# A change to a kernel

A Trainium2 kernel in raw Bass for eight cores. Each change is traced through the code before it is run; then its result is given, and at the end why.

## The inputs

From the reference program:

~~~python
D_MODEL = 1024
BATCH = 8
SEQ = 2048
DEPTH = 2
MIX_WIDTH = D_MODEL // 2
RET_HEADS = 4
RET_V_DIM = MIX_WIDTH // RET_HEADS
RET_QK_DIM = RET_V_DIM // 2
RET_CHUNK = 128
SC_WIDTH = MIX_WIDTH
SC_KERNEL = 3
CF_WIDTH = MIX_WIDTH
CF_KERNEL = 31
N_BRANCH = 3
D_FF = int(round(8 * D_MODEL / 3 / 256)) * 256
FFN_KERNEL = 3
ROPE_BASE = 10000.0
EPS = 1e-6
IN_SIZES = [RET_HEADS * RET_QK_DIM, RET_HEADS * RET_QK_DIM, MIX_WIDTH, MIX_WIDTH,
            SC_WIDTH, SC_WIDTH, SC_WIDTH, CF_WIDTH, CF_WIDTH, N_BRANCH * D_MODEL]
IN_WIDTH = sum(IN_SIZES)
def setup_inputs(seed: int = 0) -> dict:
    key = jax.random.key(seed)
    ks = jax.random.split(key, 20)
    f32 = jnp.float32
    def w(k, shape, fan_in):
        return jax.random.normal(k, shape, f32) * (fan_in ** -0.5)
    def gain(k, shape):
        return 1.0 + 0.02 * jax.random.normal(k, shape, f32)
    def small(k, shape):
        return 0.01 * jax.random.normal(k, shape, f32)
    L = DEPTH
    return {
        "x": jax.random.normal(ks[0], (BATCH, SEQ, D_MODEL), f32),
        "norm_mix_pre": gain(ks[1], (L, D_MODEL)),
        "norm_mix_post": gain(ks[2], (L, D_MODEL)),
        "norm_ffn_pre": gain(ks[3], (L, D_MODEL)),
        "norm_ffn_post": gain(ks[4], (L, D_MODEL)),
        "w_in": w(ks[5], (L, D_MODEL, IN_WIDTH), D_MODEL),
        "w_ret_out": w(ks[6], (L, MIX_WIDTH, D_MODEL), MIX_WIDTH),
        "sc_conv_w": w(ks[7], (L, SC_KERNEL, SC_WIDTH), SC_KERNEL),
        "w_sc_out": w(ks[8], (L, SC_WIDTH, D_MODEL), SC_WIDTH),
        "cf_conv_w": w(ks[9], (L, CF_KERNEL, CF_WIDTH), CF_KERNEL),
        "cf_conv_b": small(ks[10], (L, CF_WIDTH)),
        "cf_ln_g": gain(ks[11], (L, CF_WIDTH)),
        "cf_ln_b": small(ks[12], (L, CF_WIDTH)),
        "w_cf_out": w(ks[13], (L, CF_WIDTH, D_MODEL), CF_WIDTH),
        "w_o": w(ks[14], (L, D_MODEL, D_MODEL), D_MODEL),
        "w_up": w(ks[15], (L, D_MODEL, 2 * D_FF), D_MODEL),
        "ffn_conv_w": w(ks[16], (L, FFN_KERNEL, 2 * D_FF), FFN_KERNEL),
        "w_down": w(ks[17], (L, D_FF, D_MODEL), D_FF),
    }
~~~

## The kernel

This version passes the check below. Parts that the changes do not touch are left out, as marked.

~~~python
import numpy as np
import concourse.bass as bass
import concourse.mybir as mybir
from concourse.bass_utils import run_bass_kernel_spmd
F32 = mybir.dt.float32
BF16 = mybir.dt.bfloat16
AF = mybir.ActivationFunctionType
ALU = mybir.AluOpType
D = 1024
SEQ = 2048
NL = 2
NFF = 22
# ... lines 13 to 18 stand in the diff
NCST = 1186
def _blk(w):
    K, n = w.shape
# ... lines 22 to 32 left out
    for name, kc, n in blocks:
# ... lines 34 to 67 left out
    for name, kc, n in blocks:
# ... lines 69 to 71 left out
def prep_pv(inp, l):
    pv = np.zeros((128, NPV), np.float32)
# ... lines 74 to 113 left out
class Sem:
    def __init__(self, nc, name):
        self.name = name
        self.h = nc.alloc_semaphore(name=name)
        self.n = 0
        self.at = {}
    def inc(self, key, by=1):
        self.n += by
        self.at[key] = self.n
        return by
    def note(self, key):
        self.at[key] = self.n
    def count(self, key):
        return self.at.get(key, 0)
class Sketch:
    def wait_ge(self, *a):
        return self
    def then_inc(self, *a):
        return self
# ... lines 133 to 140 left out
    def wait_ge(self, sem, key):
        v = sem.count(key)
        if self.past.get(sem.name, 0) < v:
            self.past[sem.name] = v
            self.e.wait_ge(sem.h, v)
class Banks:
    def __init__(self, first):
        self.first = first
        self.at = {}
# ... lines 150 to 154 left out
    def take(self, key, sem, freed_key, n=1, at=None):
        if at is None:
            if n == 2:
                self.g += self.g % 2
            at = self.g % self.size
            self.g += n
        free = self.freed[at:at + n]
        self.freed[at:at + n] = [(sem, freed_key)] * n
        self.at[key] = at
        return at, (free[0] if n == 1 else free)
def build():
# ... lines 166 to 169 left out
    pv_d = nc.dram_tensor("pv", [128, NL, NPV], F32, kind="ExternalInput").ap()
# ... lines 171 to 174 left out
    X = nc.alloc_sbuf_tensor("X", [128, 8, D], F32)
    HT = nc.alloc_sbuf_tensor("HT", [128, 8, 1024], BF16)
    RING = nc.alloc_sbuf_tensor("RING", [128, RING_B // 2], BF16)
    CST = nc.alloc_sbuf_tensor("CST", [128, NCST], F32)
    PV = nc.alloc_sbuf_tensor("PVt", [128, NL, NPV], F32)
    GPOST = nc.alloc_sbuf_tensor("GPOST", [128, D], F32)
    GPRE = nc.alloc_sbuf_tensor("GPRE", [128, D], F32)
# ... lines 182 to 188 stand in the diff
    HC = nc.alloc_sbuf_tensor("HC", [128, 2, NFF, 2], F32)
    HCT = nc.alloc_sbuf_tensor("HCT", [128, 2, NFF], F32)
    SM = nc.alloc_sbuf_tensor("SMALL", [128, 64], F32)
    NRM = nc.alloc_sbuf_tensor("NRM", [128, 4, 8], F32)
    HALF = nc.alloc_sbuf_tensor("HALF", [128, 4], F32)
    PS = nc.alloc_psum_tensor("PS", [128, 8, 512], F32)
    ARENA = nc.alloc_sbuf_tensor("arena", [128, 105 * 512], BF16)
    def place(kb, shape, dtype):
        n = int(np.prod(shape))
        o = int(kb * 512)
        a = ARENA[:, o:o + n * (2 if dtype == F32 else 1)]
        if dtype == F32:
            a = a.bitcast(F32)
        if len(shape) == 1:
            return a
        if len(shape) == 2:
            return a.rearrange("p (a b) -> p a b", a=shape[0])
        return a.rearrange("p (a b c) -> p a b c", a=shape[0], b=shape[1])
# ... lines 207 to 213 stand in the diff
    ON, AA = [place(60 + 2 * i, [512], F32) for i in range(2)], [place(64 + i, [512], BF16) for i in range(2)]
    PJ, BJ = [place(66 + 3 * i, [1026], BF16) for i in range(2)], [place(72 + 2 * i, [1024], BF16) for i in range(2)]
    DGS = [place(76 + i, [3, 128], BF16) for i in range(2)]
    G, CB = place(78, [4, 1056], BF16), [place(24 + 2 * j, [1024], BF16) for j in range(4)]
# ... lines 218 to 224 left out
    WD, ACTT = place(0, [NFF, 1024], BF16), place(44, [NFF, 1024], BF16)
    ACC = [[place(88 + 8 * i + 4 * gv, [1024], F32) for gv in range(2)] for i in range(2)]
    PN = {"f": [place(76 + 4 * i, [1024], F32) for i in range(2)], "m": [place(88 + 4 * i, [1024], F32) for i in range(2)]}
    HN = {"f": [place(84 + 2 * i, [1024], BF16) for i in range(2)], "m": [place(96 + 2 * i, [1024], BF16) for i in range(2)]}
    SQ = {"f": [place(72 + 2 * i, [1024], BF16) for i in range(2)], "m": [place(100 + 2 * i, [1024], BF16) for i in range(2)]}
# ... lines 230 to 232 left out
    NS = 4
    stream = [(s, name) for s in range(NS) for name, _, _ in blocks if not name.startswith("wd")]
    block_no = {b: i for i, b in enumerate(stream)}
    lies, over = [], []
# ... lines 237 to 242 left out
        over.append(max([j for j in range(i) if lies[j][0] < top + size and lies[j][1] > top], default=-1))
# ... lines 244 to 249 left out
    with nc.cleanup_on_exit():
        id_in, cst_in, pv_in, wd_in = Sem(nc, "id_in"), Sem(nc, "cst_in"), Sem(nc, "pv_in"), Sem(nc, "wd_in")
        gpost_in, gpre_in = Sem(nc, "gpost_in"), Sem(nc, "gpre_in")
        x_in = [Sem(nc, "x_in%d" % i) for i in range(8)]
        rope_in = [Sem(nc, "rope_in%d" % i) for i in range(2)]
# ... lines 255 to 260 stand in the diff
        ln_pool, ln_act, mrg_act, post_act, up_act = Sem(nc, "ln_pool"), Sem(nc, "ln_act"), Sem(nc, "mrg_act"), Sem(nc, "post_act"), Sem(nc, "up_act")
        cst_dve = Sem(nc, "cst_dve")
        pre_dve, qk_dve, ret_dve, sc_dve = Sem(nc, "pre_dve"), Sem(nc, "qk_dve"), Sem(nc, "ret_dve"), Sem(nc, "sc_dve")
# ... lines 264 to 270 stand in the diff
                pre_pool, post_pool, ret_pool, up_pool, ln_pool]
        banks = Banks((cst_in, "none"))
        def bank(key):
            return PS[:, banks.at[key], :]
# ... lines 275 to 281 left out
        HS = [0, 2, 1, 3]
        def tensor_prog(pe):
            def block_ready(s, name):
                i = block_no[(s, name)]
                pe.wait_ge(ring_in[i % 8], i)
            def ht_ready(s, sub, t):
                pe.wait_ge(pre_act, (s, sub, t, "ht"))
            def transposes(s, sub, t, spare=None):
                k = (s, sub, t)
                if spare is None:
                    b, free = banks.take(("tr",) + k, pre_act, k + ("ht",))
                    pe.wait_ge(*free)
                else:
                    banks.at[("tr",) + k] = spare
                pe.wait_ge(pre_dve, k + ("hn",))
                for kc in range(8):
                    tr = pe.e.transpose(out=bank_w(("tr",) + k)[:, kc * 128:(kc + 1) * 128], in_=HN[sub][t % 2][:, kc * 128:(kc + 1) * 128],
                                        identity=IDB[:])
                tr.then_inc(pre_mm.h, pre_mm.inc(k))
            def qk(s, which, pt):
                W = ring(s, which)
                block_ready(s, which)
                ht_ready(s, "m", pt * 4 + 3)
                key = (s, which, pt)
                b, free = banks.take(("qk",) + key, qk_act, key, 2)
                for f in free:
                    pe.wait_ge(*f)
                for c in range(2):
                    for kc in range(8):
                        t = pe.e.matmul(PS[:, b + c, :], lhsT=W[:, kc, c * 128:(c + 1) * 128],
                                        rhs=HT[:, kc, pt * 512:(pt + 1) * 512], start=kc == 0, stop=kc == 7)
                t.then_inc(qk_mm.h, qk_mm.inc(key))
                if pt == 1:
                    qk_mm.note(("block", block_no[(s, which)]))
            def ret_vg(s, i):
                tok = slice(i * 128, (i + 1) * 128)
# ... lines 318 to 325 left out
                t.then_inc(ret_mm.h, ret_mm.inc(k + ("v",)))
# ... lines 327 to 331 left out
                t.then_inc(ret_mm.h, ret_mm.inc(k + ("g",)))
            def ret_scores(s, i):
                tok = slice(i * 128, (i + 1) * 128)
# ... lines 335 to 337 left out
                pe.wait_ge(qk_dve, (s, "rope", "k", i // 4))
                for c in range(2):
                    t = pe.e.transpose(out=bank_b(("kt",) + k)[:, c * 128:(c + 1) * 128], in_=KT[:, c, tok], identity=IDB[:])
                t.then_inc(ret_mm.h, ret_mm.inc(k + ("kt",)))
# ... lines 342 to 344 left out
                pe.wait_ge(qk_dve, (s, "rope", "q", i // 4))
                for h in range(4):
                    o = HS[h]
                    rows = slice((h % 2) * 64, (h % 2) * 64 + 64)
                    t = pe.e.matmul(bank(("s%d" % (o // 2),) + k)[:, (o % 2) * 128:(o % 2) * 128 + 128],
                                    lhsT=KT[rows, h // 2, tok], rhs=QT[rows, h // 2, tok], start=True, stop=True)
                t.then_inc(ret_mm.h, ret_mm.inc(k + ("s",)))
            def ret_out(s, i):
                l, hf = s % 2, s // 2
                n = hf * 8 + i
                tok = slice(i * 128, (i + 1) * 128)
                k = (s, i)
                for ab in range(2):
                    b, free = banks.take(("o%d" % ab,) + k, ret_act, k + ("on",), at=6 + ab)
                    pe.wait_ge(*free)
                pe.wait_ge(ret_act, k + ("v",))
                pe.wait_ge(ret_dve, k + ("sm1",))
# ... lines 362 to 375 stand in the diff
                    pe.wait_ge(*free)
                    pe.wait_ge(ret_dve, k + ("kz",))
# ... lines 378 to 380 left out
                    t.then_inc(ret_mm.h, ret_mm.inc(k + ("kv",)))
            def ret_tail(s, i):
# ... lines 383 to 385 left out
                pe.wait_ge(ret_dve, k + ("aa",))
                for k4 in range(4):
                    t = pe.e.transpose(out=bank_b(("at",) + k)[:, k4 * 128:(k4 + 1) * 128],
                                       in_=AA[i % 2][:, k4 * 128:(k4 + 1) * 128], identity=IDB[:])
# ... lines 390 to 396 stand in the diff
                        cf_front(s, 0, 1)
                        qk(s, "k", 1)
# ... lines 399 to 443 left out
                    sc_tail(s, j)
                sc_mm.note(("end", s))
            def cf_front(s, j, pt):
                W = ring(s, "cf%d" % j)
                block_ready(s, "cf%d" % j)
                for c in range(2):
                    key = (s, j, pt, c)
                    b, free = banks.take(("cf",) + key, cf_dve, (s, j, pt))
                    if c == 1:
                        banks.freed[b] = (cf_act, key)
                    pe.wait_ge(*free)
                    for kc in range(8):
                        t = pe.e.matmul(PS[:, b, :], lhsT=W[:, kc, c * 128:(c + 1) * 128],
                                        rhs=HT[:, kc, pt * 512:(pt + 1) * 512], start=kc == 0, stop=kc == 7)
                    t.then_inc(cf_mm.h, cf_mm.inc(key))
                if pt == 1:
                    cf_mm.note(("block", block_no[(s, "cf%d" % j)]))
            def cf_conv(s, j):
                for pt in range(2):
# ... lines 463 to 465 left out
                    pe.wait_ge(sh_in[j], s)
# ... lines 467 to 531 left out
            def up(s):
                def take(j):
                    at = []
                    for gv in range(2):
                        b, free = banks.take(("up", s, j, gv), up_dve, (s, j, gv), 2)
                        for f in free:
                            pe.wait_ge(*f)
                        at.append(b)
                    return at
                def half(at, j, gv, pt):
                    W = ring(s, "up%d" % j)
                    for kc in range(8):
                        u = pe.e.matmul(PS[:, at[gv] + pt, :], lhsT=W[:, kc, gv * 128:(gv + 1) * 128],
                                        rhs=HT[:, kc, pt * 512:(pt + 1) * 512], start=kc == 0, stop=kc == 7)
                    if pt == 1:
# ... lines 547 to 559 stand in the diff
                transposes(s, "f", late[1], spare[1])
                half(at[1], 1, 1, 0)
                ht_ready(s, "f", late[0])
# ... lines 563 to 573 left out
            def down(s):
                for t in range(8):
                    k = (s + 1, "m", t)
# ... lines 577 to 588 stand in the diff
                y_mm.note(("down", s))
            pe.wait_ge(cst_dve, "idb")
            for t in range(4):
                transposes(0, "m", t)
            for s in range(NS):
# ... lines 594 to 600 stand in the diff
                sc(s)
                merge(s)
                wo(s)
                up(s)
                down(s)
        def scalar_prog(act):
            def square_y(k):
# ... lines 608 to 613 stand in the diff
                s, sub, t = k
                if s in (0, 2) and sub == "m":
# ... lines 616 to 623 stand in the diff
                act.wait_ge(pre_mm, k)
                act.e.activation(out=HT[:, :, t * 128:(t + 1) * 128], in_=bank_w(("tr",) + k).rearrange("p (a b) -> p a b", b=128),
                                 func=AF.Copy).then_inc(pre_act.h, pre_act.inc(k + ("ht",)))
            def boundary(s, sub, lag):
                for t in range(8):
                    square_y((s, sub, t))
                    if s < NS:
                        if t >= 1:
                            square_x((s, sub, t - 1))
                        if t >= lag:
                            evict((s, sub, t - lag))
                if s < NS:
                    square_x((s, sub, 7))
# ... lines 637 to 652 stand in the diff
                act.wait_ge(ret_mm, (s, i - 2, "kv"))
                act.e.activation(out=VB[i % 2], in_=bank(("v",) + k), func=AF.Copy).then_inc(ret_act.h, ret_act.inc(k + ("v",)))
                act.wait_ge(ret_mm, k + ("g",))
                act.wait_ge(ret_dve, (s, i - 2, "aa"))
                act.e.activation(out=SG[i % 2], in_=bank(("g",) + k), func=AF.Silu).then_inc(ret_act.h, ret_act.inc(k + ("g",)))
            def ret_norm(s, i):
# ... lines 659 to 667 stand in the diff
                k = (s, i)
                act.wait_ge(ret_mm, k + ("at",))
                act.e.activation(out=ART[:, :, i * 128:(i + 1) * 128], in_=bank_b(("at",) + k).rearrange("p (k n) -> p k n", n=128),
                                 func=AF.Copy).then_inc(ret_act.h, ret_act.inc(k + ("art",)))
# ... lines 672 to 682 left out
            def cf_front(s, j, pt):
                key = (s, j, pt, 1)
                act.wait_ge(cf_mm, key)
                if j > 0:
                    act.wait_ge(cf_dve, (s, j - 1, pt))
                act.e.activation(out=SB[pt], in_=bank(("cf",) + key), func=AF.Tanh, scale=0.5).then_inc(cf_act.h, cf_act.inc(key))
# ... lines 689 to 694 stand in the diff
                    act.wait_ge(cf_mm, key + ("u",))
                    act.e.activation(out=CB[j][:, sl], in_=bank(("cf",) + key + ("u",)), func=AF.Identity, bias=bias
                                     ).then_inc(cf_act.h, cf_act.inc(key + ("cb",)))
                    act.e.activation(out=CSQ[j][:, sl], in_=bank(("cf",) + key + ("u",)), func=AF.Square, bias=bias
                                     ).then_inc(cf_act.h, cf_act.inc(key + ("csq",)))
            def ln_mean(s):
                act.wait_ge(ln_mm, (s, "m"))
                act.e.activation(out=MU, in_=pair(("ln", s, "m")), func=AF.Copy).then_inc(ln_act.h, ln_act.inc((s, "mu")))
                act.e.activation(out=RSTD, in_=pair(("ln", s, "m")), func=AF.Square).then_inc(ln_act.h, ln_act.inc((s, "msq")))
            def ln_root(s):
# ... lines 705 to 707 left out
                act.e.activation(out=RSTD, in_=RSTD, func=AF.Exp, scale=-0.5).then_inc(ln_act.h, ln_act.inc((s, "rstd")))
# ... lines 709 to 713 left out
            def merge(s):
                for f in range(8):
                    for pt in range(2):
                        for br in range(3):
# ... lines 718 to 720 left out
                            act.e.activation(out=SGM[br], in_=bank(("mg",) + key), func=AF.Tanh, scale=0.5).then_inc(mrg_act.h, mrg_act.inc(key))
            def up(s):
                l, hf = s % 2, s // 2
                for j in range(NFF):
                    for gv, col in ((0, PV_FGW), (1, PV_FVW)):
                        key = (s, j, gv)
                        act.wait_ge(up_mm, key)
                        act.wait_ge(up_pool, (s, j - 2))
# ... lines 729 to 734 left out
                    act.e.activation(out=ACC[j % 2][0], in_=ACC[j % 2][0], func=AF.Silu).then_inc(up_act.h, up_act.inc((s, j, "s")))
            for t in range(8):
                square_x((0, "m", t))
# ... lines 738 to 757 stand in the diff
                        cf_front(s, (i + 1) // 2, (i + 1) % 2)
                    elif i == 7:
                        cf_conv(s, 0)
# ... lines 761 to 778 left out
        def vector_prog(dve):
            def post_gain(k):
                s, sub, t = k
                dve.wait_ge(gpost_in, (s, sub))
                dve.wait_ge(y_mm, k)
                dve.wait_ge(post_act, k)
                dve.e.tensor_tensor(out=PN[sub][t % 2], in0=pair(("y",) + k), in1=GPOST[:], op=ALU.mult
                                    ).then_inc(post_dve.h, post_dve.inc(k + ("t",)))
            def post_add(k):
                s, sub, t = k
                dve.wait_ge(post_pool, k)
                dve.wait_ge(post_dve, k + ("t",))
                dve.e.scalar_tensor_tensor(out=X[:, t, :], in0=PN[sub][t % 2], scalar=NRM[:, 1, t:t + 1], in1=X[:, t, :],
                                           op0=ALU.mult, op1=ALU.add).then_inc(post_dve.h, post_dve.inc(k + ("x",)))
            def pre(k):
# ... lines 794 to 799 stand in the diff
                for t in range(8):
                    post_gain((s, sub, t))
                    post_add((s, sub, t))
                    if s < NS and t >= 1:
                        pre((s, sub, t - 1))
                if s < NS:
# ... lines 806 to 826 stand in the diff
                    xi = CST[:, C_XI:C_XI + 256].rearrange("p (c n) -> p c n", n=128)
                    dve.e.tensor_tensor(out=QXT[:, :, cols].rearrange("p c (r n) -> p c r n", n=128),
                                        in0=QT[:, :, cols].rearrange("p c (r n) -> p c r n", n=128),
                                        in1=xi.unsqueeze(2).to_broadcast([128, 2, 4, 128]), op=ALU.mult
                                        ).then_inc(qk_dve.h, qk_dve.inc((s, "qx", pt)))
            def ret_front(s, i):
# ... lines 833 to 835 left out
                dve.wait_ge(ret_mm, k + ("kt",))
                dve.wait_ge(ret_mm, (s, i - 2, "kv"))
                dve.e.tensor_tensor(out=KZ[i % 2], in0=bank_b(("kt",) + k)[:, 0:256], in1=zsfull, op=ALU.mult
                                    ).then_inc(ret_dve.h, ret_dve.inc(k + ("kz",)))
                dve.wait_ge(ret_mm, k + ("s",))
                dve.wait_ge(ret_mm, (s, i - 2, "o"))
                for ab in range(2):
                    dve.e.tensor_tensor(out=SMK[i % 2][:, ab * 256:(ab + 1) * 256], in0=bank(("s%d" % ab,) + k)[:, 0:256],
                                        in1=dmask[:, ab * 256:(ab + 1) * 256], op=ALU.mult
                                        ).then_inc(ret_dve.h, ret_dve.inc(k + ("sm%d" % ab,)))
            def ret_state(s, i):
# ... lines 847 to 852 stand in the diff
                        dve.wait_ge(ret_dve, ("state", s))
                    else:
                        dve.wait_ge(ret_dve, (s, i - 1, "rb"))
                    for p in range(2):
                        for jj in range(2):
                            rows = slice(jj * 64, (jj + 1) * 64)
                            t = dve.e.scalar_tensor_tensor(
                                out=RS[rows, l, p, :], in0=RS[rows, l, p, :], scalar=CST[rows, C_GC + p:C_GC + p + 1],
                                in1=bank(("kv",) + k)[rows, p * 256 + jj * 128:p * 256 + (jj + 1) * 128], op0=ALU.mult, op1=ALU.add)
# ... lines 862 to 879 stand in the diff
                dve.wait_ge(ret_dve, k + ("mv",))
                dve.wait_ge(ret_pool, k + ("rstd",))
                dve.e.scalar_tensor_tensor(out=SM[:, 12:16], in0=mv3[:, :, 0], scalar=-1.0, in1=SM[:, 4:8], op0=ALU.mult, op1=ALU.mult
                                           ).then_inc(ret_dve.h, ret_dve.inc(k + ("nmr",)))
                dve.wait_ge(ret_act, k + ("on",))
                dve.wait_ge(ret_act, k + ("g",))
                dve.wait_ge(ret_mm, (s, i - 2, "at"))
                dve.e.tensor_tensor(out=AA[i % 2], in0=ON[i % 2], in1=SG[i % 2], op=ALU.mult).then_inc(ret_dve.h, ret_dve.inc(k + ("aa",)))
# ... lines 888 to 915 left out
            def cf_taps(s):
                l = s % 2
                dve.wait_ge(cf_mm, (s - 1, 3, 1, "u"))
                dve.wait_ge(qk_dve, (s, "rope", "q", 1))
# ... lines 920 to 924 left out
            def cf_front(s, j, pt):
                l, hf = s % 2, s // 2
                if pt == 0:
                    dve.e.memset(G[:, j, 1054:1056], 0.0)
                    if hf == 0:
                        dve.e.memset(G[:, j, 0:30], 0.0)
                    else:
                        dve.e.tensor_copy(out=G[:, j, 0:30], in_=GH[:, l, j, :])
                key = (s, j, pt)
                dve.wait_ge(cf_mm, key + (0,))
                dve.wait_ge(cf_act, key + (1,))
                dve.e.scalar_tensor_tensor(out=G[:, j, 30 + pt * 512:30 + (pt + 1) * 512], in0=SB[pt], scalar=1.0, in1=bank(("cf",) + key + (0,)),
                                           op0=ALU.add, op1=ALU.mult).then_inc(cf_dve.h, cf_dve.inc(key))
                if pt == 1:
                    dve.wait_ge(cf_dve, (s, j, 1))
                    dve.e.tensor_copy(out=GH[:, l, j, :], in_=G[:, j, 1024:1054]).then_inc(cf_dve.h, cf_dve.inc((s, j, "gh")))
# ... lines 941 to 968 left out
            def halos(s):
# ... lines 970 to 972 left out
                dve.wait_ge(up_act, (s - 2, NFF - 1, 1))
# ... lines 974 to 981 left out
            def up(s):
# ... lines 983 to 986 left out
                for j in range(NFF):
                    for gv, col in ((0, PV_FGW), (1, PV_FVW)):
# ... lines 989 to 992 left out
                        dve.e.scalar_tensor_tensor(out=acc[:, 1:1024], in0=u[:, 0:1023], scalar=PV[:, l, c + 1:c + 2], in1=acc[:, 1:1024],
                                                   op0=ALU.mult, op1=ALU.add).then_inc(up_dve.h, up_dve.inc(key + (1,)))
# ... lines 995 to 1004 left out
            dve.e.memset(RB[:], 0.0).then_inc(ret_dve.h, ret_dve.inc(("state", 0)))
            ret_dve.note(("state", 1))
            dve.wait_ge(id_in, "id")
# ... lines 1008 to 1011 left out
            dve.wait_ge(cst_in, "cst")
            for s in range(NS):
# ... lines 1014 to 1036 stand in the diff
                            dve.wait_ge(pv_in, "pv")
                    elif i == 2:
                        cf_taps(s)
# ... lines 1040 to 1051 left out
        def pool_prog(pool):
            loaded = [0]
# ... lines 1054 to 1068 left out
            def load(i):
                s, name = stream[i]
                o, kc, n = offs[name]
                lo, hi = lies[i]
                if over[i] >= 0:
                    pool.wait_ge(*used(over[i]))
                if i >= 8:
                    pool.wait_ge(*used(i - 8))
# ... lines 1077 to 1086 stand in the diff
                pool.e.tensor_tensor(out=dst, in0=dst, in1=HALF[:, 0:n], op=ALU.pow).then_inc(sem.h, sem.inc(key))
            def root_y(k):
                t = k[2]
                pool.wait_ge(post_act, k)
                root(NRM[:, 1, t:t + 1], NRM[:, 0, t:t + 1], 1, post_pool, k, 4 * EPS if k[1] == "f" else EPS)
            def root_x(k):
                t = k[2]
                pool.wait_ge(pre_act, k + ("ss",))
                root(NRM[:, 3, t:t + 1], NRM[:, 2, t:t + 1], 1, pre_pool, k)
            def boundary(s, sub):
                for t in range(8):
                    root_y((s, sub, t))
                    if s < NS and t >= 1:
                        root_x((s, sub, t - 1))
                if s < NS:
                    root_x((s, sub, 7))
# ... lines 1103 to 1111 stand in the diff
                for i in range(8):
                    if i == 1:
                        load_after(block_no[(s, "k")])
                    elif i == 2:
                        load_after(block_no[(s, "q")])
                    pool.wait_ge(ret_dve, (s, i, "mv"))
# ... lines 1118 to 1120 left out
                for j in range(4):
# ... lines 1122 to 1124 left out
                    pool.e.tensor_tensor(out=LNT[j % 2], in0=LNT[j % 2], in1=RSTD, op=ALU.mult).then_inc(ln_pool.h, ln_pool.inc((s, j)))
                for f in range(8):
                    load_after(block_no[(s, "gb%d" % f)])
                boundary(s, "f")
                load_after(block_no[(s, "wo1")])
# ... lines 1130 to 1137 stand in the diff
                                         in_=wst_d[s % 2, :, o:o + 2048].rearrange("p (a b) -> p a b", b=512)
                                         ).then_inc(wd_in.h, wd_in.inc((s, c), 16))
                    pool.wait_ge(up_act, (s, j, "s"))
                    pool.wait_ge(up_dve, (s, j, 1))
                    pool.e.tensor_tensor(out=ACTT[:, j, :], in0=ACC[j % 2][1], in1=ACC[j % 2][0], op=ALU.mult
                                         ).then_inc(up_pool.h, up_pool.inc((s, j)))
                load_after(block_no[(s, "up%d" % (NFF - 1))])
                boundary(s + 1, "m")
        def sync_prog(sp):
            def x_load(s, t):
                n = s // 2 * 8 + t
                sp.e.dma_start(out=X[:, t, :], in_=x_d[n * 128:(n + 1) * 128, :]).then_inc(x_in[t].h, x_in[t].inc(s, 16))
            def gains(s, sub):
                if sub == "f":
                    sp.e.dma_start(out=GPOST[:], in_=gbc_d[s % 2, 1]).then_inc(gpost_in.h, gpost_in.inc((s, sub), 16))
                    sp.e.dma_start(out=GPRE[:], in_=gbc_d[s % 2, 2]).then_inc(gpre_in.h, gpre_in.inc((s, sub), 16))
                    return
                if s > 0:
                    sp.e.dma_start(out=GPOST[:], in_=gbc_d[(s - 1) % 2, 3]).then_inc(gpost_in.h, gpost_in.inc((s, sub), 16))
                if s < NS:
                    sp.e.dma_start(out=GPRE[:], in_=gbc_d[s % 2, 0]).then_inc(gpre_in.h, gpre_in.inc((s, sub), 16))
            def rope(s, pt):
                c = s // 2 * 1024 + pt * 512
                sp.e.dma_start(out=ROPE[pt], in_=rope_d[:, :, c:c + 512].rearrange("t p n -> p t n")
                               ).then_inc(rope_in[pt].h, rope_in[pt].inc(s, 16))
            x_load(0, 0)
            gains(0, "m")
            sp.e.dma_start(out=ident_f, in_=cst_d[:, C_ID:C_ID + 128]).then_inc(id_in.h, id_in.inc("id", 16))
            for t in range(1, 4):
                x_load(0, t)
            rope(0, 0)
            for t in range(4, 8):
                x_load(0, t)
# ... lines 1171 to 1177 stand in the diff
                    sp.wait_ge(cf_dve, (s, j, "gh"))
                    for d in range(4):
                        for c in range(4):
                            sp.e.dma_start(out=SH[j][d * 32:(d + 1) * 32, c, :], in_=G[c * 32:(c + 1) * 32, j, d:d + 1052]
                                           ).then_inc(sh_in[j].h, sh_in[j].inc(s, 16))
                sp.wait_ge(pre_dve, (s, "f", 7, "hn"))
                gains(s + 1, "m")
                if s % 2 == 1:
                    for t in range(8):
                        n = s // 2 * 8 + t
                        sp.wait_ge(post_dve, (s + 1, "m", t, "x"))
                        sp.e.dma_start(out=out_d[n * 128:(n + 1) * 128, :], in_=X[:, t, :]).then_inc(out_sent[t].h, out_sent[t].inc(s, 16))
                        if s + 1 < NS:
                            sp.wait_ge(out_sent[t], s)
                            x_load(s + 1, t)
                if s + 1 < NS:
                    sp.wait_ge(y_mm, ("down", s))
                    rope(s + 1, 0)
                    rope(s + 1, 1)
            for t in range(8):
                sp.wait_ge(out_sent[t], NS - 1)
        for prog in (tensor_prog, scalar_prog, vector_prog, pool_prog, sync_prog):
            prog(Eng(Sketch()))
        for s in sems:
# ... lines 1202 to 1222 left out
def kernel(**inputs):
# ... lines 1224 to 1226 left out
    pv = np.ascontiguousarray(np.stack([prep_pv(inputs, l) for l in range(NL)], axis=1))
# ... lines 1228 to 1236 left out
~~~

## The check

Each version is built for the chip and then run in the instruction-level simulator with its race detector on. The run must end, and the outputs must be finite and agree with the reference within bounds. A version can fail by a data race, a semaphore race, a deadlock, NaN or inf, wrong values, a read of memory that it has not written, or a refusal by the build. The simulator fills memory that was never written with NaN and refuses most reads of bytes that still belong to an earlier tile.

## Change 1, to the kernel above

~~~diff
--- before.py
+++ after.py
@@ -13,6 +13,7 @@
 EPS = 1e-6
 RING_B = 32 * 1024
 LAG = {"m": 3, "f": 2}
+WD_AT = (1, 2, 4, 6, 7, 9, 11, 12, 14, 16, 17)
 PV_MIXPRE, PV_FFNPRE, PV_SCW, PV_CFW, PV_CFB, PV_LNG, PV_LNB, PV_FGW, PV_FVW = 0, 8, 16, 28, 156, 160, 164, 168, 234
 NPV = 300
 C_ID, C_DM, C_XI, C_ZS, C_GC, C_DL = 0, 128, 640, 896, 1152, 1154
@@ -182,7 +183,7 @@
     IDB = nc.alloc_sbuf_tensor("IDB", [128, 128], BF16)
     ONEC = nc.alloc_sbuf_tensor("ONEC", [128, 128], BF16)
     RS = nc.alloc_sbuf_tensor("RS", [128, NL, 2, 128], F32)
-    RB = nc.alloc_sbuf_tensor("RB", [128, NL, 2, 128], BF16)
+    RB = nc.alloc_sbuf_tensor("RB", [128, NL, 2, 256], BF16)
     PH = nc.alloc_sbuf_tensor("PH", [128, NL, 4, 2], BF16)
     GH = nc.alloc_sbuf_tensor("GH", [128, NL, 4, 30], BF16)
     FH = nc.alloc_sbuf_tensor("FH", [128, NL, 2, NFF, 2], F32)
@@ -207,7 +208,7 @@
     ART, AST, ACFT = place(0, [4, 1024], BF16), place(8, [4, 1024], BF16), place(16, [4, 1024], BF16)
     QT, KT, QXT = place(24, [2, 1024], BF16), place(28, [2, 1024], BF16), place(32, [2, 1024], BF16)
     ROPE = [place(66, [2, 512], F32), place(36, [2, 512], F32)]
-    T1, PQ = [place(40 + 4 * i, [2, 512], F32) for i in range(2)], [place(8 + 4 * i, [2, 512], F32) for i in range(2)]
+    PR, PX = [place(40 + 4 * i, [2, 512], F32) for i in range(2)], [place(8 + 4 * i, [2, 512], F32) for i in range(2)]
     CX, SB = [place(48 + 2 * i, [512], F32) for i in range(2)], [place(48 + 2 * i, [512], F32) for i in range(2)]
     VB, SG = [place(52 + i, [512], BF16) for i in range(2)], [place(54 + i, [512], BF16) for i in range(2)]
     KZ, SMK = [place(56 + i, [256], BF16) for i in range(2)], [place(58 + i, [512], BF16) for i in range(2)]
@@ -255,6 +256,7 @@
         ring_in = [Sem(nc, "ring_in%d" % i) for i in range(8)]
         out_sent = [Sem(nc, "out_sent%d" % i) for i in range(8)]
         sh_in = [Sem(nc, "sh_in%d" % i) for i in range(4)]
+        px_in = [Sem(nc, "px_in%d" % i) for i in range(2)]
         pre_mm, qk_mm, ret_mm, sc_mm = Sem(nc, "pre_mm"), Sem(nc, "qk_mm"), Sem(nc, "ret_mm"), Sem(nc, "sc_mm")
         cf_mm, ln_mm, mrg_mm, y_mm, up_mm = Sem(nc, "cf_mm"), Sem(nc, "ln_mm"), Sem(nc, "mrg_mm"), Sem(nc, "y_mm"), Sem(nc, "up_mm")
         pre_act, qk_act, ret_act, sc_act, cf_act = Sem(nc, "pre_act"), Sem(nc, "qk_act"), Sem(nc, "ret_act"), Sem(nc, "sc_act"), Sem(nc, "cf_act")
@@ -264,7 +266,7 @@
         cf_dve, ln_dve, mrg_dve, post_dve = Sem(nc, "cf_dve"), Sem(nc, "ln_dve"), Sem(nc, "mrg_dve"), Sem(nc, "post_dve")
         up_dve = Sem(nc, "up_dve")
         pre_pool, post_pool, ret_pool, up_pool = Sem(nc, "pre_pool"), Sem(nc, "post_pool"), Sem(nc, "ret_pool"), Sem(nc, "up_pool")
-        sems = [id_in, cst_in, pv_in, wd_in, gpost_in, gpre_in, *x_in, *rope_in, *ring_in, *out_sent, *sh_in,
+        sems = [id_in, cst_in, pv_in, wd_in, gpost_in, gpre_in, *x_in, *rope_in, *ring_in, *out_sent, *sh_in, *px_in,
                 pre_mm, qk_mm, ret_mm, sc_mm, cf_mm, ln_mm, mrg_mm, y_mm, up_mm,
                 pre_act, qk_act, ret_act, sc_act, cf_act, ln_act, mrg_act, post_act, up_act,
                 cst_dve, pre_dve, qk_dve, ret_dve, sc_dve, cf_dve, ln_dve, mrg_dve, post_dve, up_dve,
@@ -362,14 +364,14 @@
                 if n > 0:
                     pe.wait_ge(ret_dve, before(s, i) + ("rb",))
                     pe.wait_ge(qk_dve, (s, "qx", i // 4))
-                for h in range(4):
-                    o = HS[h]
-                    rows = slice((h % 2) * 64, (h % 2) * 64 + 64)
-                    out = bank(("o%d" % (o // 2),) + k)[:, (o % 2) * 128:(o % 2) * 128 + 128]
-                    t = pe.e.matmul(out, lhsT=SMK[i % 2][:, o * 128:(o + 1) * 128], rhs=VB[i % 2][:, h * 128:(h + 1) * 128],
-                                    start=True, stop=n == 0)
+                for p in range(2):
+                    out = bank(("o%d" % p,) + k)
                     if n > 0:
-                        t = pe.e.matmul(out, lhsT=QXT[rows, h // 2, tok], rhs=RB[rows, l, h // 2, :], start=False, stop=True)
+                        pe.e.matmul(out[:, 0:256], lhsT=QXT[:, p, tok], rhs=RB[:, l, p, :], start=True, stop=False)
+                    for h in (2 * p, 2 * p + 1):
+                        cols = slice((h % 2) * 128, (h % 2) * 128 + 128)
+                        t = pe.e.matmul(out[:, cols], lhsT=SMK[i % 2][:, HS[h] * 128:(HS[h] + 1) * 128],
+                                        rhs=VB[i % 2][:, h * 128:(h + 1) * 128], start=n == 0, stop=n == 0 or h % 2 == 1)
                 t.then_inc(ret_mm.h, ret_mm.inc(k + ("o",)))
                 if n < 15:
                     b, free = banks.take(("kv",) + k, ret_dve, k + ("rs",))
@@ -390,7 +392,6 @@
                 t.then_inc(ret_mm.h, ret_mm.inc(k + ("at",)))
             def ret(s):
                 banks.size = 6
-                cf_front(s, 0, 0)
                 for i in range(8):
                     ret_vg(s, i)
                     if i == 0:
@@ -547,13 +548,14 @@
                         u.then_inc(up_mm.h, up_mm.inc((s, j, gv)))
                         if gv == 1:
                             up_mm.note(("block", block_no[(s, "up%d" % j)]))
-                at = [take(0), take(1)]
-                spare = [at[1][0] + 1, at[1][1] + 1, at[1][0] + 1]
+                at = [take(0)]
                 late = list(range(8 - LAG["m"], 8))
                 ht_ready(s, "f", 3)
                 block_ready(s, "up0")
                 half(at[0], 0, 0, 0)
                 half(at[0], 0, 1, 0)
+                at.append(take(1))
+                spare = [at[1][0] + 1, at[1][1] + 1, at[1][0] + 1]
                 transposes(s, "f", late[0], spare[0])
                 block_ready(s, "up1")
                 half(at[1], 1, 0, 0)
@@ -577,12 +579,15 @@
                     b, free = banks.take(("y",) + k, post_dve, k + ("t",), 2)
                     for f in free:
                         pe.wait_ge(*f)
-                    pe.wait_ge(up_pool, (s, NFF - 1))
+                    if t == 0:
+                        order = [(h, kc) for h in range(2) for kc in range(NFF - 1)] + [(0, NFF - 1), (1, NFF - 1)]
+                    else:
+                        order = [(h, kc) for h in range(2) for kc in range(NFF)]
                     pe.wait_ge(wd_in, (s, 10))
-                    for h in range(2):
-                        for kc in range(NFF):
-                            y = pe.e.matmul(PS[:, b + h, :], lhsT=ACTT[:, kc, t * 128:(t + 1) * 128], rhs=WD[:, kc, h * 512:(h + 1) * 512],
-                                            start=kc == 0, stop=kc == NFF - 1)
+                    for h, kc in order:
+                        pe.wait_ge(up_pool, (s, max(kc, NFF - 2)))
+                        y = pe.e.matmul(PS[:, b + h, :], lhsT=ACTT[:, kc, t * 128:(t + 1) * 128], rhs=WD[:, kc, h * 512:(h + 1) * 512],
+                                        start=kc == 0, stop=kc == NFF - 1)
                     y.then_inc(y_mm.h, y_mm.inc(k))
                     if s + 1 < NS and t >= LAG["f"]:
                         transposes(s + 1, "m", t - LAG["f"])
@@ -594,7 +599,10 @@
                 qk(s, "k", 0)
                 transposes(s, "m", 6 if s > 0 else 4)
                 qk(s, "q", 0)
-                for t in range(7 if s > 0 else 5, 8):
+                if s == 0:
+                    transposes(s, "m", 5)
+                cf_front(s, 0, 0)
+                for t in range(7 if s > 0 else 6, 8):
                     transposes(s, "m", t)
                 ret(s)
                 ln(s)
@@ -608,6 +616,7 @@
                 t = k[2]
                 act.wait_ge(y_mm, k)
                 act.wait_ge(post_act, (k[0], k[1], t - 2))
+                act.wait_ge(pre_act, (k[0], k[1], t - 2, "ss"))
                 act.e.activation(out=SQ[k[1]][t % 2], in_=pair(("y",) + k), func=AF.Square, scale=1.0 / 32.0,
                                  accum_out=NRM[:, 0, t:t + 1]).then_inc(post_act.h, post_act.inc(k))
             def square_x(k):
@@ -616,8 +625,9 @@
                     act.wait_ge(x_in[t], s)
                 else:
                     act.wait_ge(post_dve, k + ("x",))
-                act.wait_ge(pre_mm, (s, sub, t - 2))
-                act.e.activation(out=HN[sub][t % 2], in_=X[:, t, :], func=AF.Square, scale=1.0 / 32.0,
+                act.wait_ge(post_act, k)
+                act.wait_ge(pre_act, (s, sub, t - 2, "ss"))
+                act.e.activation(out=SQ[sub][t % 2], in_=X[:, t, :], func=AF.Square, scale=1.0 / 32.0,
                                  accum_out=NRM[:, 2, t:t + 1]).then_inc(pre_act.h, pre_act.inc(k + ("ss",)))
             def evict(k):
                 s, sub, t = k
@@ -637,16 +647,13 @@
                     if sub == "f":
                         for t in range(8 - lag, 8):
                             evict((s, sub, t))
-            def exchange(s, which, pt):
+            def qk(s, which, pt):
                 key = (s, which, pt)
-                w = 0 if which == "k" else 1
                 b = banks.at[("qk",) + key]
-                act.wait_ge(qk_dve, key + (0,))
+                act.wait_ge(qk_mm, key)
                 if pt == 1:
                     act.wait_ge(qk_dve, (s, "rope", which, 0))
-                for r in range(4):
-                    a = act.e.activation(out=PQ[w][(r ^ 1) * 32:(r ^ 1) * 32 + 32], in_=PS[r * 32:(r + 1) * 32, b:b + 2, :], func=AF.Copy)
-                a.then_inc(qk_act.h, qk_act.inc(key))
+                act.e.activation(out=PR[0 if which == "k" else 1], in_=PS[:, b:b + 2, :], func=AF.Copy).then_inc(qk_act.h, qk_act.inc(key))
             def ret_front(s, i):
                 k = (s, i)
                 act.wait_ge(ret_mm, k + ("v",))
@@ -659,9 +666,8 @@
                 k = (s, i)
                 act.wait_ge(ret_dve, k + ("nmr",))
                 for h in range(4):
-                    o = HS[h]
                     a = act.e.activation(out=ON[i % 2][:, h * 128:(h + 1) * 128],
-                                         in_=bank(("o%d" % (o // 2),) + k)[:, (o % 2) * 128:(o % 2) * 128 + 128],
+                                         in_=bank(("o%d" % (h // 2),) + k)[:, (h % 2) * 128:(h % 2) * 128 + 128],
                                          func=AF.Identity, scale=SM[:, 4 + h:5 + h], bias=SM[:, 12 + h:13 + h])
                 a.then_inc(ret_act.h, ret_act.inc(k + ("on",)))
             def ret_tail(s, i):
@@ -689,6 +695,7 @@
             def cf_conv(s, j):
                 l = s % 2
                 bias = PV[:, l, PV_CFB + j:PV_CFB + j + 1]
+                act.wait_ge(pv_in, "pv")
                 for pt in range(2):
                     key = (s, j, pt)
                     sl = slice(pt * 512, (pt + 1) * 512)
@@ -738,20 +745,20 @@
                 if 1 <= t <= 4:
                     evict((0, "m", t - 1))
             for s in range(NS):
+                qk(s, "k", 0)
                 evict((s, "m", 6 if s > 0 else 4))
-                exchange(s, "k", 0)
-                for t in range(7 if s > 0 else 5, 8):
+                qk(s, "q", 0)
+                if s == 0:
+                    evict((s, "m", 5))
+                cf_front(s, 0, 0)
+                for t in range(7 if s > 0 else 6, 8):
                     evict((s, "m", t))
-                exchange(s, "q", 0)
-                if s == 0:
-                    act.wait_ge(pv_in, "pv")
-                cf_front(s, 0, 0)
                 for i in range(8):
                     ret_front(s, i)
                     if i == 0:
                         cf_front(s, 0, 1)
-                        exchange(s, "k", 1)
-                        exchange(s, "q", 1)
+                        qk(s, "k", 1)
+                        qk(s, "q", 1)
                     if i >= 1:
                         ret_norm(s, i - 1)
                     if 1 <= i < 7:
@@ -794,6 +801,7 @@
                 s, sub, t = k
                 dve.wait_ge(pre_pool, k)
                 dve.wait_ge(gpre_in, (s, sub))
+                dve.wait_ge(pre_mm, (s, sub, t - 2))
                 dve.e.scalar_tensor_tensor(out=HN[sub][t % 2], in0=X[:, t, :], scalar=NRM[:, 3, t:t + 1], in1=GPRE[:],
                                            op0=ALU.mult, op1=ALU.mult).then_inc(pre_dve.h, pre_dve.inc(k + ("hn",)))
             def boundary(s, sub):
@@ -806,21 +814,19 @@
                     pre((s, sub, 7))
             def cosine(s, which, pt):
                 key = (s, which, pt)
-                b = banks.at[("qk",) + key]
+                w = 0 if which == "k" else 1
                 dve.wait_ge(rope_in[pt], s)
-                dve.wait_ge(qk_mm, key)
-                dve.e.tensor_tensor(out=T1[0 if which == "k" else 1], in0=PS[:, b:b + 2, :],
-                                    in1=ROPE[pt][:, 0, :].unsqueeze(1).to_broadcast([128, 2, 512]), op=ALU.mult
+                dve.wait_ge(px_in[w], (s, pt))
+                dve.e.tensor_tensor(out=PR[w], in0=PR[w], in1=ROPE[pt][:, 0, :].unsqueeze(1).to_broadcast([128, 2, 512]), op=ALU.mult
                                     ).then_inc(qk_dve.h, qk_dve.inc(key + (0,)))
             def sine(s, which, pt):
                 key = (s, which, pt)
                 w, dst = (0, KT) if which == "k" else (1, QT)
                 cols = slice(pt * 512, (pt + 1) * 512)
-                dve.wait_ge(qk_act, key)
-                dve.e.tensor_tensor(out=PQ[w], in0=PQ[w], in1=ROPE[pt][:, 1, :].unsqueeze(1).to_broadcast([128, 2, 512]), op=ALU.mult
+                dve.e.tensor_tensor(out=PX[w], in0=PX[w], in1=ROPE[pt][:, 1, :].unsqueeze(1).to_broadcast([128, 2, 512]), op=ALU.mult
                                     ).then_inc(qk_dve.h, qk_dve.inc(key + (1,)))
                 dve.wait_ge(qk_dve, key + (1,))
-                dve.e.tensor_tensor(out=dst[:, :, cols], in0=T1[w], in1=PQ[w], op=ALU.add
+                dve.e.tensor_tensor(out=dst[:, :, cols], in0=PR[w], in1=PX[w], op=ALU.add
                                     ).then_inc(qk_dve.h, qk_dve.inc((s, "rope", which, pt)))
                 if which == "q":
                     dve.wait_ge(qk_dve, (s, "rope", which, pt))
@@ -847,6 +853,16 @@
                 l, hf = s % 2, s // 2
                 n = hf * 8 + i
                 k = (s, i)
+                dve.wait_ge(ret_mm, k + ("o",))
+                dve.wait_ge(ret_act, (s, i - 1, "on"))
+                for h in range(4):
+                    t = dve.e.bn_stats(out=SM[:, 40 + h * 6:46 + h * 6],
+                                       in_=bank(("o%d" % (h // 2),) + k)[:, (h % 2) * 128:(h % 2) * 128 + 128])
+                t.then_inc(ret_dve.h, ret_dve.inc(k + ("bst",)))
+                dve.wait_ge(ret_dve, k + ("bst",))
+                for h in range(4):
+                    t = dve.e.bn_aggr(out=SM[:, 20 + h * 2:22 + h * 2], in_=SM[:, 40 + h * 6:46 + h * 6])
+                t.then_inc(ret_dve.h, ret_dve.inc(k + ("mv",)))
                 if n < 15:
                     dve.wait_ge(ret_mm, k + ("kv",))
                     if i == 0:
@@ -862,18 +878,10 @@
                     t.then_inc(ret_dve.h, ret_dve.inc(k + ("rs",)))
                     dve.wait_ge(ret_dve, k + ("rs",))
                     dve.wait_ge(ret_mm, k + ("o",))
-                    dve.e.tensor_copy(out=RB[:, l], in_=RS[:, l]).then_inc(ret_dve.h, ret_dve.inc(k + ("rb",)))
-                dve.wait_ge(ret_mm, k + ("o",))
-                dve.wait_ge(ret_act, (s, i - 1, "on"))
-                for h in range(4):
-                    o = HS[h]
-                    t = dve.e.bn_stats(out=SM[:, 40 + h * 6:46 + h * 6],
-                                       in_=bank(("o%d" % (o // 2),) + k)[:, (o % 2) * 128:(o % 2) * 128 + 128])
-                t.then_inc(ret_dve.h, ret_dve.inc(k + ("bst",)))
-                dve.wait_ge(ret_dve, k + ("bst",))
-                for h in range(4):
-                    t = dve.e.bn_aggr(out=SM[:, 20 + h * 2:22 + h * 2], in_=SM[:, 40 + h * 6:46 + h * 6])
-                t.then_inc(ret_dve.h, ret_dve.inc(k + ("mv",)))
+                    for jj in range(2):
+                        rows = slice(jj * 64, (jj + 1) * 64)
+                        t = dve.e.tensor_copy(out=RB[rows, l, :, jj * 128:(jj + 1) * 128], in_=RS[rows, l])
+                    t.then_inc(ret_dve.h, ret_dve.inc(k + ("rb",)))
             def ret_norm(s, i):
                 k = (s, i)
                 mv3 = SM[:, 20:28].rearrange("p (h t) -> p h t", t=2)
@@ -1014,23 +1022,22 @@
                 if s >= 2:
                     ret_dve.at[("state", s)] = ret_dve.count((s - 2, 7, "rb"))
                 cosine(s, "k", 0)
+                sine(s, "k", 0)
+                cf_front(s, 0, 0)
                 cosine(s, "q", 0)
-                sine(s, "k", 0)
                 sine(s, "q", 0)
-                cf_front(s, 0, 0)
                 for i in range(8):
                     if i == 0:
                         cf_front(s, 0, 1)
-                        cosine(s, "k", 1)
                     ret_front(s, i)
-                    if i == 0:
-                        sine(s, "k", 1)
                     if i >= 1:
                         ret_norm(s, i - 1)
                     if 1 <= i < 7:
                         cf_front(s, (i + 1) // 2, (i + 1) % 2)
                     ret_state(s, i)
                     if i == 0:
+                        cosine(s, "k", 1)
+                        sine(s, "k", 1)
                         cosine(s, "q", 1)
                         sine(s, "q", 1)
                         if s == 0:
@@ -1077,10 +1084,11 @@
                 pool.e.dma_start(out=RING[:, lo // 2:hi // 2].rearrange("p (a b) -> p a b", b=512),
                                  in_=wst_d[s % 2, :, o:o + kc * n].rearrange("p (a b) -> p a b", b=512)
                                  ).then_inc(ring_in[i % 8].h, ring_in[i % 8].inc(i, 16))
-            def load_after(done):
-                while loaded[0] < len(stream) and max(over[loaded[0]], loaded[0] - 8) <= done:
+            def load_after(done, most=99):
+                while most > 0 and loaded[0] < len(stream) and max(over[loaded[0]], loaded[0] - 8) <= done:
                     load(loaded[0])
                     loaded[0] += 1
+                    most -= 1
             def root(dst, src, n, sem, key, eps=EPS):
                 pool.e.tensor_scalar(out=dst, in0=src, scalar1=eps, scalar2=None, op0=ALU.add).then_inc(sem.h, sem.inc(key + ("eps",)))
                 pool.wait_ge(sem, key + ("eps",))
@@ -1103,9 +1111,8 @@
             pool.e.memset(HALF[:], -0.5).then_inc(ret_pool.h, ret_pool.inc("half"))
             pool.wait_ge(ret_pool, "half")
             for t in range(8):
-                if t in (0, 1, 4, 5, 6):
-                    load(loaded[0])
-                    loaded[0] += 1
+                if t == 0 or t >= 2:
+                    load_after(-1, 1)
                 root_x((0, "m", t))
             load_after(-1)
             for s in range(NS):
@@ -1130,8 +1137,8 @@
                 for j in range(NFF):
                     if j > 0:
                         load_after(block_no[(s, "up%d" % (j - 1))])
-                    if j % 2 == 1:
-                        c = j // 2
+                    if j in WD_AT:
+                        c = WD_AT.index(j)
                         o = offs["wd%d" % c][0]
                         pool.wait_ge(y_mm, ("block", block_no[(s, "wo1")]))
                         pool.e.dma_start(out=WD[:, 2 * c:2 * c + 2, :].rearrange("p k (a b) -> p (k a) b", b=512),
@@ -1171,7 +1178,17 @@
             sp.e.dma_start(out=CST[:, C_DM:], in_=cst_d[:, C_DM:]).then_inc(cst_in.h, cst_in.inc("cst", 16))
             rope(0, 1)
             sp.e.dma_start(out=PV[:], in_=pv_d).then_inc(pv_in.h, pv_in.inc("pv", 16))
+            def exchange(s, which, pt):
+                w = 0 if which == "k" else 1
+                sp.wait_ge(qk_act, (s, which, pt))
+                for r in range(4):
+                    sp.e.dma_start(out=PX[w][(r ^ 1) * 32:(r ^ 1) * 32 + 32], in_=PR[w][r * 32:(r + 1) * 32]
+                                   ).then_inc(px_in[w].h, px_in[w].inc((s, pt), 16))
             for s in range(NS):
+                exchange(s, "k", 0)
+                exchange(s, "q", 0)
+                exchange(s, "k", 1)
+                exchange(s, "q", 1)
                 sp.wait_ge(pre_dve, (s, "m", 7, "hn"))
                 gains(s, "f")
                 for j in range(4):
~~~

### Trace

1. The hunks, in order.
   - `WD_AT` is added. `RB` grows to `[128, NL, 2, 256]`. `T1, PQ` become `PR, PX` at the same places. Two `px_in` semaphores are added.
   - `ret_out` takes one 256-column matmul on `RB` per pair, then two `SMK` matmuls per bank.
   - `cf_front(s,0,0)` moves ahead of the last transposes.
   - `up` delays `take(1)`. `down` reorders t=0.
   - `square_x` writes `SQ`, not `HN`, and `pre` gains a `pre_mm` wait.
   - ACT copies q/k to `PR`, SP swaps 32-row blocks into `PX`, and DVE rotates in place.
   - `bn_stats` precedes the state update, and `RB` gets two copies.
   - The first pool loads and the WD loads are respaced.

2. Does the wider `RB` fit? Growth is 1024 bytes. The main sums are X 32768, HT 16384, RING 32768, CST 4744, PV 2400, GPOST+GPRE 8192, IDB+ONEC 512, RS 2048, RB 2048, PH 32, GH 480, FH 704, HC+HCT 528, SM+NRM+HALF 400 and arena 107520. The total is 211528. The Trainium skill's SBUF page gives about 208 KiB usable, so about 1,200 bytes remain.

3. Is the `RB` operand right, zeros included?
   - `dve.e.memset(RB[:], 0.0)` covers all 256 columns. The copies write only `RB[rows, l, :, jj*128:(jj+1)*128]` from `RS[rows, l]`, both [64,2,128].
   - Rows jj*64 of `RS` hold head 2p+jj, since its update reads `kv` at `p*256 + jj*128`. The matrix is therefore block diagonal, and `QXT[:, p, tok]` against it gives head 2p in columns 0:128 and head 2p+1 in 128:256.
   - `RB` is outside the arena, so its off-diagonal zeros stay.

4. Do the accumulation flags hold?
   - For n=0, each head has start=True and stop=True on its own columns. The second start clears bits but not data, and nothing is added afterwards.
   - For n=5, the `RB` matmul has start=True over columns 0:256, setting their bits; the `SMK` matmuls have start=False and add. For even heads `stop` stays False. The Trainium skill's PSUM page says the last flag has no observable effect, so the sum in columns 0:128 stands.
   - The two banks are separate. `SMK` still uses `HS[h]`, matching the unchanged score layout. `bn_stats` and `ret_norm` both moved to `h // 2` and `h % 2`, agreeing with `out`.

5. Is `RB` ordered? PE waits `before(s,i)+("rb",)`; the inc is on the second copy, behind the first on VectorE's FIFO. Overwrite follows `ret_mm` "o". `bn_stats` waits "o" itself and `(s,i-1,"on")` before rewriting SM, so the waits moved with the block.

6. Who writes `PR` and `PX` before they are read?
   - ACT waits `qk_mm` and writes `PR[w]`. SP waits `qk_act` and moves four blocks to `(r^1)*32`. DVE waits `px_in[w]` at `(s,pt)`. r=0,1,2,3 fill rows 32, 0, 96, 64, so all 128 partitions are written.
   - `px_in` reaches 64 for (0,0) and 128 for (0,1). Could pt=1 transfers help satisfy the 64? ACT's pt=1 copy waits `("rope", which, 0)`, which follows the 64 wait. So only one batch is in flight per semaphore, and waits are for its full count.
   - In-place cosine destroys `PR` only after the DMA reads have landed. `PX` pt=1 writes follow the rope of pt=0. The add waits key (1), a later count than key (0) on the same semaphore.

7. Do `PR` (40..48) and `PX` (8..16) trample WD (0..44) or ACTT (44..88) of s-1? `qk(s,"k",0)` follows `down(s-1)` on PE, and the Trainium skill says matmuls complete in program order. `qk_mm` therefore comes after every down read. AST shares 8..16, but PE's scores for i≥4 wait for both rope halves before `sc`; the AST writers are left out.

8. Can SP or DVE block? SP starts pass s with exchanges that need q,1 in ret i=0. Before them it has issued rope and the gains for m; gains f are not needed until wo. DVE's `cosine(k,1)` now follows `ret_state(0)`, which needs PE's i=0 output. PE's q1 bank wait is on earlier users, and `qk_act(q,1)` needs only rope q 0. PE first waits for rope 1 at i=4. No cycle.

9. Do PE and ACT orders match for the moved `cf_front`? At s=0 PE does k0, tr4, q0, tr5, cf00, tr6, tr7; ACT does k0, evict 4, q0, evict 5, cf00, evict 6, 7. Banks: tr0-3 on 0-3, k0 on 4-5, tr4 on 6, q0 on 0-1, tr5 on 2, cf on 3 and 4, tr6 on 5, tr7 on 6. Each is freed by an earlier ACT step. At s>0 both do k0, 6, q0, cf00, 7. DVE's memset of G[:, 0] (78..) overlaps ACTT, but `cosine(k,0)` already waited `px_in`, after down.

10. Does `HN` stay protected? `pre` waits `pre_mm` of t-2, and first ownership comes through `pre_pool`, behind `y_mm`. In the f phase pre(7) waits tr5 in `up`; `take(1)` needs at most `post_gain(7)`, ahead of pre(7) on DVE. No cycle. For s=0, pre(7) waits tr5, after q0, and q0's banks need only evicts 0 and 1.

11. `SQ` now has two writers. x(t-1) waits `post_act` of t-1; y(t) waits `post_act` t-2 and "ss" t-2. At s=0 `post_act` counts 0, and at s=4 the "ss" count is 0. All prior writers of the slot are covered.

12. `down` t=0: kc≤20 waits `up_pool` 20, the last two wait 21, and `y_mm` comes after both. PN, SQ and HN reuse of ACC is thus behind the pool's last read. Each half has its own bank, starts at kc=0 and ends at 21.

13. `WD_AT` has 11 entries up to 17, and the `wo1` wait stays. PE waits for (s,10), the total of all eleven. Initial loads: t=0 and 2..7 give at most seven, then `load_after(-1)` takes what remains. The `pv_in` wait moved on ACT to `cf_conv`, ahead of its bias read; no printed ACT use of PV comes earlier.

14. Forecast: no fault found. The riskiest new access is SP's DMA into `PX` beside the in-place cosine on `PR`, closed by `dve.wait_ge(px_in[w], (s, pt))` and ACT's wait on rope pt 0. Remaining doubt lies in omitted AST and bank lines and in the unstopped even-head groups.

Verdict before the run: it passes the check (chance of passing: 80 in 100).

### Result

The version failed with a data race.

~~~text
RaceCondition: Single-core race (core 0)
READ(HT) without proper synchronization with prior op WRITE(HT) which is Activation instruction #19, but this READ is only synchronized with Activation instructions through #18.
Prior Instruction I-12915 : ACT Activation out=[dt.bfloat16@HT_set+896:[[8192, 128], [1024, 8], [1, 128]]] in=[dt.bfloat16@PS_set+6144:[[8192, 128], [1, 1024]], 0, 1, 0] func=ActivationFunctionType.Copy  update:S[pre_act]++1
Current Instruction I-276 :  PE Matmult out=[dt.float32@PS_set+2560:[[4096, 128], [1, 512]]] in=[dt.bfloat16@HT_set+512:[[8192, 128], [1, 512]], dt.bfloat16@RING_set+4096:[[16384, 128], [1, 128]]] start_tensor_calc=True stop_tensor_calc=False tile_size=(128, 128) tile_position=(0, 0) 
~~~

## Trying a fix

The message names bfloat16 element offsets of HT. ACT's write at 896 is token tile 7, the eviction from bank 6 (6144/1024). PE's read at 512, into bank 5 (2560/512), covers tokens 512 to 1023 and is the `kc=0`, `c=0` matmul of `cf_front(0, 0, 1)`. That function waits for its weights and banks but never for HT; `qk(s, "k", 1)`, which waits for tile 7, comes after it. ACT's order counts eviction 6 as #18 and eviction 7 as #19. Moving `cf_front(s, 0, 0)` ahead of `transposes(s, "m", t)` puts tiles 6 and 7 on banks 5 and 6. If the left-out `ret_vg` takes two banks, as is likely, bank 5 supplies only the wait for tile 6; the old order likely waited for tile 7 through bank 4. The read needs its own wait inside `cf_front`, independent of bank rotation.

~~~diff
--- before.py
+++ after.py
@@ -448,4 +448,5 @@
                 W = ring(s, "cf%d" % j)
                 block_ready(s, "cf%d" % j)
+                ht_ready(s, "m", pt * 4 + 3)
                 for c in range(2):
                     key = (s, j, pt, c)
~~~

For pt=0 tile 3 suffices and `qk(s, "k", 0)` has already waited for it. For pt=1 the wait covers tile 7 in every pass. ACT evicts tile 7 before `ret_front(s, 0)`, and PE has already issued its transpose, so no cycle forms. No semaphore or space is added. Remaining risk is a fault hidden by the early stop, chiefly the DMA exchange, left-out arena users or the unstopped even-head sums. Chance of passing: 77 in 100.

The patched version passed the check.

The run confirms that the missing wait was the only fault the check met, and the unstopped even-head sums passed too; the patched version was not run on a chip. The added `ht_ready` cures the fault and keeps the whole change. It gives up no valid overlap, since pt=1 reads tile 7. The try guessed at the left-out `ret_vg`. The message bears out its count: step 9's map ends with the counter at 15, and with `banks.size = 6` the read's bank 5 is slot 17, so two slots were taken between. Which keys those two takes waited for in the old order rests on lines left out.

## Why change 1 failed

A bank's free wait orders PE behind the bank's last user, not behind what that user's engine does later. A matmul's SBUF operand needs a wait, there or earlier on PE, that covers the operand's last write. The engines run in parallel and synchronize only through semaphores, so a chip could read stale HT here (not run). Before the change, the order of the last column block was an accident of the rotation, through a bank that `ret_vg` likely retook.

The trace in hindsight. Step 9 stopped short, and step 14's "no fault found" was therefore wrong. Step 9 worked out the right map, "tr6 on 5, tr7 on 6", and closed with "Each is freed by an earlier ACT step". That answers only who may overwrite a bank. It assumed, without checking, that the moved `cf_front` and the calls after it still had their HT operand ordered.

Two printed bodies side by side would have shown the gap: `cf_front` had `block_ready` and `pe.wait_ge(*free)`, while `qk` also has `ht_ready(s, "m", pt * 4 + 3)`. The map also stopped at tr7, before `banks.size = 6` and the pt = 1 call.

The recounted SBUF total of step 2 holds. Step 13's count of initial loads cannot be settled: a `load_after(-1, 1)` call loads nothing once `over` for the next block is 0 or more, and the block sizes are not printed. Step 14's doubt about the unstopped even-head groups did not show in the run of the patched version.

To carry over. When matmuls are moved among users of rotating PSUM banks, check for each one which wait orders its SBUF operand. A bank-free wait may have done that by accident, so rerun the bank counter for the later calls too, across any change of the rotation size.
